# A change to a kernel

A Trainium2 kernel in raw Bass. Each change is traced through the code before it is run; then its result is given, and at the end why.

## The inputs

From the reference program:

~~~python
D_MODEL = 1024
BATCH = 1
SEQ = 256
DEPTH = 2
DEC_BATCH = 8
DEC_SEQ = 8
PAST_LEN = 2048
PAGE_SIZE = 128
N_EVEN = (DEPTH + 1) // 2
N_ODD = DEPTH // 2
NORM_EPS = 1e-6
MLA_HEADS = 8
MLA_NOPE = 64
MLA_ROPE = 32
MLA_V = 64
MLA_Q_RANK = 384
MLA_KV_RANK = 256
MLA_LAT = MLA_KV_RANK + MLA_ROPE
MLA_SCALE = (MLA_NOPE + MLA_ROPE) ** -0.5
ROPE_THETA = 10000.0
Q_BLOCK = 128
RWKV_HEADS = 8
RWKV_HEAD = 64
RWKV_DIM = RWKV_HEADS * RWKV_HEAD
RWKV_W_LORA = 64
RWKV_A_LORA = 64
RWKV_G_LORA = 128
RWKV_PROJ = 3 * RWKV_DIM + RWKV_W_LORA + RWKV_A_LORA + RWKV_G_LORA
RWKV_SPLITS = [RWKV_DIM, 2 * RWKV_DIM, 3 * RWKV_DIM, 3 * RWKV_DIM + RWKV_W_LORA, 3 * RWKV_DIM + RWKV_W_LORA + RWKV_A_LORA]
RWKV_LN_EPS = 64e-5
EVEN_IN = MLA_Q_RANK + MLA_LAT + RWKV_PROJ
EVEN_MIX = MLA_HEADS * MLA_V + RWKV_DIM
GLA_HEADS = 4
GLA_DK = 128
GLA_DV = 256
GLA_KDIM = GLA_HEADS * GLA_DK
GLA_VDIM = GLA_HEADS * GLA_DV
GLA_GATE_RANK = 16
GLA_GATE_NORM = 16.0
GLA_CHUNK = 64
D_FF = 2816
~~~

The reference program's inputs, by name, type and shape:

~~~text
x_prompt: float32 [1, 256, 1024]
x_sample: float32 [8, 8, 1024]
cache_mla: float32 [1, 160, 128, 288]
state_rwkv: float32 [1, 8, 8, 64, 64]
state_rwkv_shift: float32 [1, 8, 1792]
state_gla: float32 [1, 8, 4, 128, 256]
page_table: int32 [8, 16]
norm_mix_even: float32 [1, 1024]
norm_ffn_even: float32 [1, 1024]
w_in_even: float32 [1, 1024, 2464]
mla_q_norm: float32 [1, 384]
mla_kv_norm: float32 [1, 256]
mla_w_uq: float32 [1, 384, 768]
mla_w_uk: float32 [1, 256, 8, 64]
mla_w_uv: float32 [1, 256, 8, 64]
rwkv_mu: float32 [1, 1792]
rwkv_w0: float32 [1, 512]
rwkv_w2: float32 [1, 64, 512]
rwkv_a0: float32 [1, 512]
rwkv_a2: float32 [1, 64, 512]
rwkv_g2: float32 [1, 128, 512]
rwkv_k_k: float32 [1, 8, 64]
rwkv_k_a: float32 [1, 8, 64]
rwkv_r_k: float32 [1, 8, 64]
rwkv_ln_g: float32 [1, 8, 64]
rwkv_ln_b: float32 [1, 8, 64]
w_out_even: float32 [1, 1024, 1024]
ffn_w_gu_even: float32 [1, 1024, 5632]
ffn_w_down_even: float32 [1, 2816, 1024]
norm_mix_odd: float32 [1, 1024]
norm_ffn_odd: float32 [1, 1024]
w_in_odd: float32 [1, 1024, 3088]
gla_a2: float32 [1, 16, 512]
gla_ab: float32 [1, 512]
gla_norm: float32 [1, 4, 256]
w_out_odd: float32 [1, 1024, 1024]
moe_router: float32 [1, 1024, 8]
moe_w_gu: float32 [1, 8, 1024, 7168]
moe_w_down: float32 [1, 8, 3584, 1024]
final_norm: float32 [1024]
~~~

## The kernel

This version passes the check below. Parts that the changes do not touch are left out, as marked.

~~~python
from contextlib import ExitStack
import numpy as np
import concourse.bass as bass
from concourse import mybir
F32 = mybir.dt.float32
F32R = mybir.dt.float32r
I32 = mybir.dt.int32
ALU = mybir.AluOpType
ACT = mybir.ActivationFunctionType
AX_X = mybir.AxisListType.X
P = 128
D = 1024
DC = D // P
SEQ, NB, DS = 256, 8, 8
TOK = SEQ + NB * DS
TILES = [(0, P), (P, P), (2 * P, NB * DS)]
PAST, PAGE = 2048, 128
NPAGE = PAST // PAGE
H = 8
NOPE, ROPE, VD = 64, 32, 64
QR, KVR = 384, 256
LAT = KVR + ROPE
SCALE = float((NOPE + ROPE) ** -0.5)
# ... lines 24 to 28 left out
GH, DK, DV = 4, 128, 256
GRANK = 16
GK, GV = GH * DK, GH * DV
ODD_IN = 2 * GK + 2 * GV + GRANK
DFF, DFE = 2816, 3584
# ... lines 34 to 49 left out
def constants():
# ... lines 51 to 76 left out
    place = np.where(pos < SEQ, pos, PAST + (pos - SEQ) % DS).astype(np.float32)
    inv = (np.float32(10000.0) ** (-np.arange(0, ROPE, 2, dtype=np.float32) / np.float32(ROPE))).astype(np.float32)
# ... lines 79 to 81 left out
    rot = np.zeros((ROPE, ROPE))
    for a in range(16):
        rot[a + 16, a] = -1.0
        rot[a, a + 16] = 1.0
# ... lines 86 to 91 stand in the diff
    f["msel"] = ((i // DS) % 4 == np.arange(4)[None, :])
    f["before"] = (i < j)
# ... lines 94 to 100 left out
    f["part"] = np.broadcast_to((96.0 * (1 + c // 8))[None], (P, 24))
    f["expert"] = np.broadcast_to((c % 8)[None], (P, 24))
    f["jobno"] = np.broadcast_to(np.repeat(np.arange(8), 24)[None], (P, 192))
    cols, at, parts = {}, 0, []
# ... lines 105 to 112 left out
        self.sem, self.n = sem, 0
def done(eng, ins, sig):
    ins.then_inc(sig.sem, 1)
    sig.n += 1
    eng.wait_ge(sig.sem, sig.n)
    return sig.n
def model(nc, A, O):
    ctx = ExitStack()
    names = [0]
    layer_sems = []
    def sem(name):
        names[0] += 1
        layer_sems.append(nc.alloc_semaphore(f"{name}_{names[0]}"))
        return layer_sems[-1]
# ... lines 127 to 135 left out
    def sbuf(scope, name, shape, dt=F32):
        names[0] += 1
        return scope.enter_context(nc.sbuf_tensor(f"{name}_{names[0]}", shape, dt))
    with ctx:
        CC, _ = constants()
        consts = sbuf(ctx, "consts", [P, sum(n for _, n in CC.values())])
        def C(name, rows=P, lo=0, hi=None):
            at, n = CC[name]
            return consts[0:rows, at + lo:at + (n if hi is None else hi)]
# ... lines 145 to 180 left out
        at, r_ = 0, []
# ... lines 182 to 189 left out
        r_OH, r_tmp = (r_[n].rearrange("p (j c) -> p j c", j=8) for n in (1, 2))
        r_s24, r_g24, r_red, r_rms = r_[9], r_[10], r_[11], r_[12][:, 0:3]
# ... lines 192 to 198 stand in the diff
            done(v, ins, dve_order)
        def ac(s, ins):
# ... lines 201 to 203 left out
        def store(eng, dst, src):
            eng.dma_start(dst, src).then_inc(stored.sem, 16)
            stored.n += 16
        def load(eng, dst, src, sig):
            eng.dma_start(dst, src).then_inc(sig.sem, 16)
# ... lines 209 to 236 left out
        def rms_steps(name, src, chunks, gain, dst, width, eps=EPS, bank=7, scratch=None):
            sq_ready, sum_ready, var_ready, rstd_ready = (sem(f"{name}_{x}") for x in ("sq", "sum", "var", "rstd"))
# ... lines 239 to 262 left out
        def projection(name, w_dram, pieces, outs, src, norm=None):
            NS, NSP, NBK = 4, 3, 8
            with ExitStack() as st:
# ... lines 266 to 270 left out
                landed = [sem(f"{name}_landed{i}") for i in range(NS)]
# ... lines 272 to 277 left out
                def shape(n):
# ... lines 279 to 285 left out
                with nc.Block() as block:
# ... lines 287 to 305 left out
                    def _(v):
                        if norm:
                            norm[0](v)
                        for i in range(len(pieces)):
                            if i < 2:
                                part = slice(DC // 2 * i, DC // 2 * (i + 1))
# ... lines 312 to 338 left out
        with ExitStack() as ev:
# ... lines 340 to 345 left out
            with ExitStack() as ml:
# ... lines 347 to 356 left out
                with ExitStack() as st:
                    NS, NSP, NBK = 4, 3, 6
# ... lines 359 to 384 left out
                    with nc.Block() as block:
# ... lines 386 to 413 left out
                        def _(t):
                            t.wait_ge(ident_in, 16)
                            for g in range(6):
                                i, half = g // 2, g % 2
# ... lines 418 to 454 left out
                        def _(s):
# ... lines 456 to 460 left out
                            for g in range(0, 6, 2):
                                s.wait_ge(turned, g + 1)
                                i, half = g // 2, g % 2
# ... lines 464 to 491 left out
                        def _(v):
                            for g in range(1, 6, 2):
                                v.wait_ge(turned, g + 1)
                                i, half = g // 2, g % 2
# ... lines 496 to 501 left out
                            def x_part(k):
                                v.wait_ge(x_hi, k + 1)
                                v.scalar_tensor_tensor(out=xlo[:, k, :], in0=xT[:, k, :], scalar=gain[:, k:k + 1], in1=xhi[:, k, :].bitcast(F32),
                                                       op0=ALU.mult, op1=ALU.subtract).then_inc(x_split, 1)
                            def split_lo(i):
                                v.wait_ge(hi_ready, i + 1)
                                v.tensor_tensor(piece_view(wlo, i % NSP, i), piece_view(ring, i % NS, i), piece_view(whi, i % NSP, i).bitcast(F32),
                                                ALU.subtract).then_inc(split, 1)
# ... lines 510 to 525 left out
                            for i in range(2, len(pieces)):
                                split_lo(i)
                                take(i - 2)
                                if i == SUM2_AT - 1:
                                    v.wait_ge(taken, 6)
                                    v.tensor_tensor(sq[:, 0:3, :], qcT[:, :, :], qcT[:, :, :], ALU.mult)
                                    v.tensor_tensor(sq[:, 3:5, :], latT[:, :, :], latT[:, :, :], ALU.mult).then_inc(sq2_ready, 1)
                                for at, rs, dst, chunks, g in ((RSQ_AT, rsq, qcT, 3, "mla_q_norm"), (RSKV_AT, rskv, latT, 2, "mla_kv_norm")):
                                    if i == at:
                                        v.wait_ge(rt2_ready, 1)
                                        dv(v, v.reciprocal(rs, rs))
                                        for k in range(chunks):
                                            v.scalar_tensor_tensor(out=dst[:, k, :], in0=dst[:, k, :], scalar=V(g, k), in1=rs, op0=ALU.mult, op1=ALU.mult)
                            take(len(pieces) - 2)
                            take(len(pieces) - 1)
# ... lines 541 to 584 stand in the diff
                    with ExitStack() as st:
                        qnT = sbuf(st, "qnT", [P, 4, TOK])
                        ukT = sbuf(st, "ukT", [P, 4, KVR])
# ... lines 588 to 599 left out
                        tot = sbuf(st, "prompt_sum", [P, H, 2])
                        inv = sbuf(st, "prompt_inv", [P, H, 2])
                        q_rope = sbuf(st, "q_rope", [ROPE, NB, NQ])
# ... lines 603 to 606 left out
                        STEPS = H + 4
                        with nc.Block() as block:
# ... lines 609 to 616 stand in the diff
                                sp.wait_ge(q_low, 2)
                                for c in range(2):
                                    sp.dma_start(q_dram[4 * c:4 * c + 4].rearrange("c r q -> (c r) q"), qsl[c].rearrange("p b q -> p (b q)")).then_inc(q_stored, 16)
# ... lines 620 to 626 stand in the diff
                                g.wait_ge(r_dve, 1)
                                po(g, g.tensor_tensor(qpT[:, :, :], qpe, C("cos").rearrange("p (o t) -> p o t", o=1).to_broadcast([P, 2, TOK]), ALU.mult))
# ... lines 629 to 631 left out
                                g.wait_ge(l_act, H)
                                g.wait_ge(l_dve, H)
                                for c in range(2):
                                    g.tensor_copy(qsl[c].rearrange("p b (h t) -> p b h t", h=H),
                                                  qlT[:, c, :, SEQ:TOK].rearrange("p h (b t) -> p b h t", b=NB)).then_inc(q_low, 1)
# ... lines 637 to 646 left out
                            def _(t):
# ... lines 648 to 663 left out
                                t.matmul(ps[5][:, 0:TOK], C("krot", ROPE), kpe[:, :], start=True, stop=True).then_inc(k_full, 1)
# ... lines 665 to 685 left out
                                def scores(h):
                                    if h >= 3:
                                        t.wait_ge(p_exp, h - 2)
                                    for q0, k1, at in ((0, P, 0), (P, SEQ, P)):
                                        for c in range(3):
                                            rows = slice(ROPE * (h % 4), ROPE * (h % 4) + ROPE)
                                            if c < 2:
                                                t.matmul(ps[h % 3][:, at:at + k1], qlT[:, c, h, q0:q0 + P], latT[:, c, 0:k1], start=(c == 0), stop=False)
                                            else:
                                                mm = t.matmul(ps[h % 3][:, at:at + k1], qpT[rows, h // 4, q0:q0 + P], kroT[rows, 0:k1], start=False, stop=True,
                                                              tile_position=(ROPE * (h % 4), 0))
                                    mm.then_inc(p_score, 1)
                                def turn_probs(h):
                                    t.wait_ge(p_prob, h + 1)
                                    if h >= 2:
                                        t.wait_ge(p_col, h - 1)
                                    for n in range(3):
                                        mm = t.transpose(ps[3 + h % 2][:, n * P:(n + 1) * P], prow[:, h % NPR, n * P:(n + 1) * P], C("ident"))
                                    mm.then_inc(p_turn, 1)
                                def values(h):
                                    t.wait_ge(p_col, h + 1)
                                    if h:
                                        t.wait_ge(p_ol, h)
                                    for c in range(2):
                                        t.matmul(ps[5][:, c * SEQ:(c + 1) * SEQ], latK[:, 0, c * P:(c + 1) * P], pcol[:, h % 2, 0:SEQ], start=True, stop=False)
                                        mm = t.matmul(ps[5][:, c * SEQ + P:(c + 1) * SEQ], latK[:, 1, c * P:(c + 1) * P], pcol[:, h % 2, SEQ:384],
                                                      start=False, stop=True)
                                    mm.then_inc(p_val, 1)
# ... lines 714 to 744 left out
                            def _(s):
# ... lines 746 to 756 left out
                                for h in range(STEPS + 1):
                                    if h < H:
# ... lines 759 to 761 left out
                                        s.activation(prow[:, h % NPR, 0:P], ps[h % 3][:, 0:P], ACT.Exp, bias=ntop[:, h, 0:1], scale=SCALE,
                                                     accum_out=tot[:, h, 0:1])
                                        s.activation(prow[:, h % NPR, P:384], ps[h % 3][:, P:384], ACT.Exp, bias=ntop[:, h, 1:2], scale=SCALE,
                                                     accum_out=tot[:, h, 1:2]).then_inc(p_exp, 1)
# ... lines 766 to 776 left out
                            def _(v):
                                v.wait_ge(table_in.sem, 16)
                                v.tensor_scalar(table[:, :], table[:, :], 0, A["cache_mla"].shape[1] - 1, ALU.max, ALU.min).then_inc(table_ready, 1)
# ... lines 780 to 791 left out
                                v.tensor_tensor(kroT[:, :], kroT[:, :], ksw[:, :], ALU.add).then_inc(kro_ready, 1)
# ... lines 793 to 800 left out
                                v.tensor_copy(q_rope[:, :, :].rearrange("p b (h t) -> p b h t", h=H),
                                              ps[7][0:ROPE, :].rearrange("p (h b t) -> p b h t", h=H, b=NB)).then_inc(q_turned, 1)
                                for h in range(STEPS + 1):
# ... lines 804 to 809 left out
                                    if h < H:
                                        v.wait_ge(p_score, h + 1)
                                        bank = ps[h % 3]
                                        diag = bank[:, :].rearrange("p (n k) -> p n k", n=4)[:, 0:3:2, :]
                                        dv(v, v.tensor_tensor(diag, diag, C("causal").rearrange("p (o k) -> p o k", o=1).to_broadcast([P, 2, P]), ALU.add))
                                        v.tensor_reduce(top[:, h, 0:1], bank[:, 0:P], AX_X, ALU.max)
                                        dv(v, v.tensor_reduce(top[:, h, 1:2], bank[:, P:384], AX_X, ALU.max))
                                        v.tensor_scalar(ntop[:, h, :], top[:, h, :], -SCALE, None, ALU.mult).then_inc(p_top, 1)
                                    if 0 <= h - 1 < H:
                                        o = h - 1
                                        v.wait_ge(p_exp, o + 1)
# ... lines 821 to 938 stand in the diff
                                        h = 2 * pr_ + x
                                        mm = t.matmul(ps[4][64 * x:64 * x + 64, pr_ * 64:(pr_ + 1) * 64], uv[:, c, h * VD:(h + 1) * VD], olS[:, c, h, :],
                                                      start=(c == 0), stop=(c == 1))
# ... lines 942 to 1005 stand in the diff
                bF = sbuf(rk, "bF", [P, 4, TOK])
                kF = sbuf(rk, "kF", [P, 4, TOK])
# ... lines 1008 to 1015 left out
                with ExitStack() as st:
# ... lines 1017 to 1030 left out
                    (sh_full, lr_full, lr_ready, mixed, st_full, st_free, tg_ready, lo_full, lo_act, sq_ready,
                     kk_full, kk_var, kk_root, rn_ready, rx_ready, bc_full, kk_ready, ex_in, ex_out, bo_ready, bo_full, b_ready, k_ready, bks_ready, bonus_ready,
                     v_full, v_taken, row_full, row_act, ar_ready) = (sem(x) for x in (
# ... lines 1034 to 1043 left out
                    X = sbuf(inv, "X", [P, 3, RH, RC])
# ... lines 1045 to 1236 left out
                                        t.matmul(ps[7][64:128, cols], vT[:, c, lo:lo + r], C("ident"), start=True, stop=True, tile_position=(0, 64))
# ... lines 1238 to 1296 left out
                                            mm = t.matmul(ps[6][64 * q:64 * q + 64, cols], bks[:, q, c, :], C("ident"), start=True, stop=True, tile_position=(0, 64 * q))
# ... lines 1298 to 1390 left out
                                    t.matmul(ps[N_BANK[pr]][hs, b * RD:(b + 1) * RD], S0T[:, b, pr, :], C("ident")[:, hs], start=True, stop=False, tile_position=(0, hs.start))
# ... lines 1392 to 1557 left out
        with ExitStack() as od:
            FC, GU, KG, HALF = DFF // P, DFF // 256, DC // 2, 2048
# ... lines 1560 to 1589 left out
            with ExitStack() as st:
                NS, NSP = 4, 3
# ... lines 1592 to 2092 left out
            with ExitStack() as st:
                NS, NSP = 4, 3
# ... lines 2095 to 2614 left out
                            last = v.tensor_tensor(r_over[:, q * NE:(q + 1) * NE], r_cnt, C("part")[:, q * NE:(q + 1) * NE], ALU.is_gt)
# ... lines 2616 to 2636 left out
                                v.tensor_tensor(r_s24[0:r, q * NE:(q + 1) * NE], slotno[0:r, i, 0:NE], C("part", r)[:, q * NE:(q + 1) * NE], ALU.subtract)
# ... lines 2638 to 2747 left out
def kernel(**inputs):
# ... lines 2749 to 2751 left out
    arrays, A, O = {}, {}, {}
# ... lines 2753 to 2755 left out
        A[name] = nc.dram_tensor(f"in_{name}", a.shape, mybir.dt.from_np(a.dtype), kind="ExternalInput").ap()
    for name, shape in _OUTS:
        O[name] = nc.dram_tensor(f"out_{name}", shape, F32, kind="ExternalOutput").ap()
# ... lines 2759 to 2761 left out
~~~

## The check

Each version is built for the chip and then run in the instruction-level simulator with its race detector on. The run must end, and the outputs must be finite and agree with the reference within bounds. A version can fail by a data race, a semaphore race, a deadlock, NaN or inf, wrong values, a read of memory that it has not written, or a refusal by the build. The simulator fills memory that was never written with NaN and refuses most reads of bytes that still belong to an earlier tile. The race detector takes semaphore waits and drains, with what follows from them, as order. Queue order serves between TensorE's matmuls and transposes, except in the row-tile case below; on another engine it does not order a compute instruction's write after an earlier compute instruction's read, whatever the distance. It also counts as data races, when nothing orders them, two engines on one PSUM bank and 32-partition quadrant, reads included; two matmuls from different row tiles of one tiling mode into one bank and quadrant; and two Pool instructions in which different Q7 cores both read or both write the same 16 partitions, the cores being counted from each operand's start partition. A wait on an engine's compute instruction covers its earlier compute instructions. Most reads of SBUF or PSUM bytes last written under another tensor's name are refused, padding included.

## Change 1, to the kernel above

~~~diff
--- before.py
+++ after.py
@@ -86,6 +86,8 @@
     f["rot4"] = np.kron(np.eye(4), rot)
     for name, block in (("krep", np.eye(ROPE)), ("krot", rot)):
         f[name] = np.concatenate([np.tile(block, (1, 4)), np.zeros((P - ROPE, P))], 0)
+    f["swap"] = (j == (i + 64) % P)
+    f["both"] = f["ident"] | f["swap"]
     bsel = np.zeros((P, NB))
     bsel[:] = (i % 64 // DS == np.arange(NB)[None, :])
     f["bsel"] = bsel
@@ -192,7 +194,8 @@
         mixers = ctx.enter_context(ExitStack())
         hT = sbuf(mixers, "hT", [P, DC, TOK])
         mixT = sbuf(mixers, "mixT", [P, DC, TOK])
-        ps = [ctx.enter_context(nc.psum_tensor(f"bank{b}", [P, 512], F32)) for b in range(8)]
+        banks = ctx.enter_context(nc.psum_tensor("bank", [P, 8, 512], F32))
+        ps = [banks[:, b, :] for b in range(8)]
         dve_order, act_order, pool_order, stored = (Signal(ctx.enter_context(nc.semaphore(x))) for x in (
             "dve_order", "act_order", "pool_order", "stored"))
         def dv(v, ins):
@@ -541,44 +544,38 @@
                 pages01 = sbuf(ml, "pages01", [P, 2, NPAGE, LAT])
                 pgT = sbuf(ml, "pgT", [P, 2, NPAGE, KVR])
                 page_in = [[sem(f"page_in{b}_{q}") for q in range(4)] for b in range(4)]
-                last_in_pool = [sem(f"last_pages_in{b}") for b in range(4)]
                 flat_hT = hT[:, :, :].rearrange("p c t -> p (c t)")
                 NQ, CB = H * DS, LAT // 32
-                qrep = flat_hT[:, 0:CB * 2 * NQ].rearrange("p (c q) -> p c q", c=CB)
-                pgR = flat_hT[:, CB * 2 * NQ:CB * 2 * NQ + 2 * NPAGE * ROPE].rearrange("p (x n r) -> p x n r", x=2, n=NPAGE)
+                qrep = flat_hT[:, 0:2 * CB * NQ].rearrange("p (b c q) -> p b c q", b=2, c=CB)
+                pgR = flat_hT[:, 2 * CB * NQ:2 * CB * NQ + 2 * NPAGE * ROPE].rearrange("p (b n r) -> p b n r", b=2, n=NPAGE)
                 olS = mixT[:, 4:8, :].rearrange("p c t -> p (c t)")[:, 0:2 * H * 64].rearrange("p (c h q) -> p c h q", c=2, h=H)
                 qsl = [qcT[:, :, :].rearrange("p c t -> p (c t)")[:, 0:512].rearrange("p (b q) -> p b q", b=NB), qhigh[:, :, :]]
                 q_dram = nc.dram_tensor("q_rows_dram", [CB, 32, NB * NQ], F32).ap()
-                q_in, q_in_pool = sem("q_in"), sem("q_in_pool")
-                def load_queries(eng, pair, landed):
+                q_in, q_in_pool = [sem(f"q_in_{x}") for x in ("first", "second")], [sem(f"q_in_pool_{x}") for x in ("even", "odd")]
+                def load_queries(eng, b, landed):
                     for g in range(4):
-                        eng.dma_start(qrep[32 * g:32 * g + 32, :, :], q_dram[:, :, 2 * NQ * pair:2 * NQ * (pair + 1)].rearrange("c r q -> r c q")).then_inc(landed, 16)
-                def page_rows(engine, pair, quads):
+                        eng.dma_start(qrep[32 * g:32 * g + 32, b % 2, :, :], q_dram[:, :, NQ * b:NQ * (b + 1)].rearrange("c r q -> r c q")).then_inc(landed, 16)
+                def page_rows(b, quads):
                     rows = {}
                     for quad in quads:
-                        for x in range(2):
-                            at = (2 * pair + x) * NPAGE + 4 * quad
-                            _, rows[quad, x] = nc.values_load_multi_w_load_instructions(
-                                table[0:1, at:at + 4], engines=(engine,), min_val=0, max_val=A["cache_mla"].shape[1] - 1,
-                                skip_runtime_bounds_check_because="VectorE has clamped the table to the pool")
+                        at = b * NPAGE + 4 * quad
+                        _, rows[quad] = nc.values_load_multi_w_load_instructions(
+                            table[0:1, at:at + 4], engines=(mybir.EngineType.SP,), min_val=0, max_val=A["cache_mla"].shape[1] - 1,
+                            skip_runtime_bounds_check_because="VectorE has clamped the table to the pool")
                     return rows
-                def load_pages(eng, pair, dst, rows, landed=page_in):
-                    for quad, x in rows:
+                def load_pages(sp, b, dst, rows):
+                    for quad in rows:
                         for n in range(4):
-                            eng.dma_start(dst[:, x, 4 * quad + n, :], A["cache_mla"][0, bass.ds(rows[quad, x][n], 1)].rearrange("o p c -> (o p) c"))\
-                              .then_inc(landed[(2 * pair + x) % 4][quad], 16)
-                QUARTERS = [(quad, x) for quad in range(4) for x in range(2)]
-                NT = len(QUARTERS) + 2
-                def turn(v, pair, rows, e):
-                    quad, x = QUARTERS[e] if e < len(QUARTERS) else (3, e - len(QUARTERS))
-                    if quad == 3 and pair:
-                        v.wait_ge(last_in_pool[(2 * pair + x) % 4], 64 * ((pair + 1) // 2))
-                    else:
-                        v.wait_ge(page_in[(2 * pair + x) % 4][quad], 64 * (pair // 2 + 1))
-                    if e < len(QUARTERS):
+                            sp.dma_start(dst[:, 4 * quad + n, :], A["cache_mla"][0, bass.ds(rows[quad][n], 1)].rearrange("o p c -> (o p) c"))\
+                              .then_inc(page_in[b % 4][quad], 16)
+                QUADS, NT = (0, 2, 1, 3), 5
+                def turn(v, b, pages, e):
+                    quad = QUADS[min(e, 3)]
+                    v.wait_ge(page_in[b % 4][quad], 64 * (b // 4 + 1))
+                    if e < 4:
                         four = slice(4 * quad, 4 * quad + 4)
-                        return v.transpose(pgT[:, x, four, :], rows[:, x, four, 0:KVR])
-                    return v.transpose(pgR[:, x, :, :], rows[:, x, :, KVR:LAT])
+                        return v.transpose(pgT[:, b % 2, four, :], pages[:, four, 0:KVR])
+                    return v.transpose(pgR[:, b % 2, :, :], pages[:, :, KVR:LAT])
                 with ExitStack() as qs:
                     qlT = sbuf(qs, "qlT", [P, 2, H, TOK])
                     qpT = sbuf(qs, "qpT", [P, 2, TOK])
@@ -609,8 +606,8 @@
                             @block.sync
                             def _(sp):
                                 sp.wait_ge(table_ready, 1)
-                                for quad in range(4):
-                                    load_pages(sp, 0, pages01, page_rows(mybir.EngineType.SP, 0, (quad,)))
+                                for b in range(2):
+                                    load_pages(sp, b, pages01[:, b], page_rows(b, QUADS))
                                 sp.wait_ge(lk_ready, 3)
                                 store(sp, O["new_mla_prompt"][0, 0].rearrange("(t p) c -> p t c", p=P), latK[:, 0:2, :])
                                 store(sp, O["new_mla_sample"][0].rearrange("b t c -> (b t) c"), latK[0:64, 2, :])
@@ -620,7 +617,8 @@
                                 sp.wait_ge(q_turned, 2)
                                 sp.dma_start(q_dram[CB - 1], q_rope[:, :, :].rearrange("p b q -> p (b q)")).then_inc(q_stored, 16)
                                 sp.wait_ge(q_stored, 48)
-                                load_queries(sp, 0, q_in)
+                                for b in range(2):
+                                    load_queries(sp, b, q_in[b])
                             @block.gpsimd
                             def _(g):
                                 g.wait_ge(r_act, 1)
@@ -821,118 +819,129 @@
                                         dv(v, v.reciprocal(inv[:, o, :], tot[:, o, :]))
                                         v.tensor_scalar(prow[:, o % NPR, 0:P], prow[:, o % NPR, 0:P], inv[:, o, 0:1], None, ALU.mult)
                                         v.tensor_scalar(prow[:, o % NPR, P:384], prow[:, o % NPR, P:384], inv[:, o, 1:2], None, ALU.mult).then_inc(p_prob, 1)
-                                    if h < NT:
-                                        turn(v, 0, pages01, h)
+                                    if h < 2 * NT:
+                                        turn(v, h // NT, pages01[:, h // NT], h % NT)
                 with ExitStack() as st:
                     pages23 = sbuf(st, "pages23", [P, 2, NPAGE, LAT])
-                    pairs = [pages01, pages23]
-                    Prow = mw[:, 0:NPAGE * P + 64]
-                    pr = mw[:, NPAGE * P + 64:NPAGE * P + 64 + (NPAGE + 1) * 2 * NQ].rearrange("p (n q) -> p n q", n=NPAGE + 1)
+                    pages = [pages01[:, 0], pages01[:, 1], pages23[:, 0], pages23[:, 1]]
+                    HALF = NPAGE // 2
+                    Prow = mw[:, 0:HALF * P]
+                    pad = mw[0:NQ, HALF * P:HALF * P + 2 * NQ].rearrange("p (b k) -> p b k", b=2)
+                    pr = mw[:, HALF * P + 2 * NQ:3 * HALF * P + 2 * NQ].rearrange("p (b i q) -> p b i q", b=2, i=HALF)
+                    prnew = mw[0:NQ, 3 * HALF * P + 2 * NQ:3 * HALF * P + 4 * NQ].rearrange("p (b q) -> p b q", b=2)
                     orow = mixT[:, 4:8, :].rearrange("p c t -> p (c t)")[:, 2 * H * 64:2 * H * 64 + KVR]
-                    small = sbuf(st, "srows", [P, 8 + 5 + 5 + 3 + 4])
-                    snew, mx, esum, m1, rsum = small[:, 0:8], small[:, 8:13], small[:, 13:18], small[:, 18:21], small[:, 21:25]
-                    (s_full, mx_ready, ex_ready, pt_full, pt_taken, v_half, v_full, sum_ready, o_ready, ot_full, ol_ready, zeroed, pg_turned, ov_full) = (
-                        sem(x) for x in ("sscore_full", "smax_ready", "sexp_ready", "probs_turned", "probs_taken", "values_half", "values_full",
-                                         "ssum_ready", "orow_ready", "orow_turned", "olat_ready", "newkeys_zeroed", "pages_turned", "ov_full"))
-                    NPAIR = NB // 2
-                    def acc(p):
-                        return ps[4 + p % 2]
+                    small = sbuf(st, "srows", [P, 8 + 2 + 8 * NB])
+                    snew, mx2 = small[0:NQ, 0:8], small[:, 8:10]
+                    mrow, bias, gap, part, total, weight = (small[:, 10 + NB * n:10 + NB * (n + 1)] for n in range(6))
+                    esum = small[:, 10 + 6 * NB:10 + 8 * NB].rearrange("p (b o) -> p b o", o=2)
+                    BIG, SMALL, VAL = banks[:, 0:4, 0:256], ps[6], ps[7]
+                    (s_full, mx_ready, ex_ready, pt_full, pt_taken, new_full, new_taken, other_full, gap_ready, part_ready, total_ready, both_full, weight_ready,
+                     v_half, v_full, o_ready, ot_full, ol_ready, zeroed, pg_turned, ov_full) = (
+                        sem(x) for x in ("sscore_full", "smax_ready", "sexp_ready", "probs_turned", "probs_taken", "newprobs_turned", "newprobs_taken",
+                                         "other_max_full", "max_gap_ready", "part_ready", "part_total_ready", "both_totals_full", "weight_ready",
+                                         "values_half", "values_full", "orow_ready", "orow_turned", "olat_ready", "newkeys_zeroed", "pages_turned", "ov_full"))
                     with nc.Block() as block:
                         @block.sync
                         def _(sp):
-                            for p in range(1, NPAIR):
-                                rows = page_rows(mybir.EngineType.SP, p, (0, 1))
-                                if p >= 2:
-                                    sp.wait_ge(v_half, p - 1)
-                                load_pages(sp, p, pairs[p % 2], rows)
-                                rows = page_rows(mybir.EngineType.SP, p, (2,))
-                                if p >= 2:
-                                    sp.wait_ge(v_full, p - 1)
-                                load_pages(sp, p, pairs[p % 2], rows)
+                            for b in range(2, NB):
+                                rows = page_rows(b, QUADS)
+                                if b >= 4:
+                                    sp.wait_ge(v_half, b - 3)
+                                load_pages(sp, b, pages[b % 4], {q: rows[q] for q in QUADS[0:2]})
+                                if b >= 4:
+                                    sp.wait_ge(v_full, b - 3)
+                                load_pages(sp, b, pages[b % 4], {q: rows[q] for q in QUADS[2:4]})
                             sp.wait_ge(stored.sem, stored.n)
                         @block.gpsimd
                         def _(g):
-                            for p in range(NPAIR):
-                                if p:
-                                    g.wait_ge(pt_full, 5 * p)
-                                g.memset(Prow[:, NPAGE * P:NPAGE * P + 64], 0.0).then_inc(zeroed, 1)
-                                if p + 1 < NPAIR:
-                                    rows = page_rows(mybir.EngineType.Pool, p + 1, (3,))
-                                    if p:
-                                        g.wait_ge(v_full, p)
-                                    load_pages(g, p + 1, pairs[(p + 1) % 2], rows, [{3: x} for x in last_in_pool])
-                                    g.wait_ge(s_full, 5 * p + 5)
-                                    load_queries(g, p + 1, q_in_pool)
+                            for b in range(NB):
+                                if b >= 2:
+                                    g.wait_ge(new_full, b - 1)
+                                g.memset(pad[:, b % 2, :], 0.0).then_inc(zeroed, 1)
+                                if b + 2 < NB:
+                                    g.wait_ge(s_full, b + 1)
+                                    load_queries(g, b + 2, q_in_pool[b % 2])
                         @block.tensor
                         def _(t):
-                            def scores(p):
-                                t.wait_ge(q_in if p == 0 else q_in_pool, 64 * max(p, 1))
-                                if p:
-                                    t.wait_ge(pg_turned, NT * p)
-                                    t.wait_ge(pt_taken, 5 * p)
+                            def scores(b):
+                                t.wait_ge(q_in[b] if b < 2 else q_in_pool[b % 2], 64 * max(b // 2, 1))
+                                if b >= 2:
+                                    t.wait_ge(pg_turned, NT * (b - 1))
+                                t.wait_ge(ex_ready, b)
                                 for c in range(CB):
-                                    for k in range(4):
-                                        rows = slice(32 * k, 32 * k + 32)
-                                        for x in range(2):
-                                            keys = pgT[rows, x, :, 32 * c:32 * c + 32] if c < CB - 1 else pgR[rows, x, :, :]
-                                            mm = t.matmul(ps[k][64 * x:64 * x + 64, :].rearrange("p (n i) -> p n i", n=NPAGE), qrep[rows, c, NQ * x:NQ * x + NQ], keys,
-                                                          start=(c == 0), stop=(c == CB - 1), tile_position=(32 * k, 64 * x))
-                                        if c == CB - 1:
-                                            mm.then_inc(s_full, 1)
+                                    for half in range(2):
+                                        few = slice(HALF * half, HALF * half + HALF)
+                                        for k in range(4):
+                                            rows = slice(32 * k, 32 * k + 32)
+                                            keys = pgT[rows, b % 2, few, 32 * c:32 * c + 32] if c < CB - 1 else pgR[rows, b % 2, few, :]
+                                            t.matmul(ps[k][64 * half:64 * half + 64, 0:256].rearrange("p (i r) -> p i r", i=HALF), qrep[rows, b % 2, c, :], keys,
+                                                     start=(c == 0), stop=(c == CB - 1), tile_position=(32 * k, 64 * half))
+                                new = slice(SEQ + b * DS, SEQ + (b + 1) * DS)
                                 for c in range(3):
-                                    for x in range(2):
-                                        b = 2 * p + x
-                                        new = slice(SEQ + b * DS, SEQ + (b + 1) * DS)
-                                        mm = t.matmul(ps[6][64 * x:64 * x + 64, 0:DS], qsl[c][:, b, :] if c < 2 else qrep[0:ROPE, CB - 1, NQ * x:NQ * x + NQ],
-                                                      latT[:, c, new] if c < 2 else kroT[0:ROPE, new], start=(c == 0), stop=(c == 2))
+                                    mm = t.matmul(ps[3][0:64, 256:256 + DS], qsl[c][:, b, :] if c < 2 else qrep[0:ROPE, b % 2, CB - 1, :],
+                                                  latT[:, c, new] if c < 2 else kroT[0:ROPE, new], start=(c == 0), stop=(c == 2))
                                 mm.then_inc(s_full, 1)
-                            def turn_probs(p):
-                                t.wait_ge(ex_ready, p + 1)
-                                for n in range(NPAGE):
-                                    mm = t.transpose(ps[n // 4][:, (n % 4) * P:(n % 4 + 1) * P], Prow[:, n * P:(n + 1) * P], C("ident"))
-                                    if n % 4 == 3:
+                            def turn_probs(b):
+                                t.wait_ge(ex_ready, b + 1)
+                                t.wait_ge(pt_taken, 2 * b)
+                                for i in range(HALF):
+                                    mm = t.transpose(ps[4 + i // 4][:, (i % 4) * P:(i % 4 + 1) * P], Prow[:, i * P:(i + 1) * P], C("ident"))
+                                    if i % 4 == 3:
                                         mm.then_inc(pt_full, 1)
-                                t.transpose(ps[6][0:64, 384:512], Prow[:, NPAGE * P:NPAGE * P + 64], C("ident")).then_inc(pt_full, 1)
-                            def values(p, quad):
-                                t.wait_ge(pt_taken, 5 * p + quad + 1)
-                                if quad == 0 and p >= 2:
-                                    t.wait_ge(o_ready, p - 1)
-                                for n in range(4 * quad, 4 * quad + 4):
-                                    for x in range(2):
-                                        mm = t.matmul(acc(p)[64 * x:64 * x + 64, 0:KVR], pr[:, n, NQ * x:NQ * x + NQ], pairs[p % 2][:, x, n, 0:KVR],
-                                                      start=(n == 0), stop=False)
-                                if quad == 1:
+                            def other_max(b):
+                                if b >= 2:
+                                    t.wait_ge(ol_ready, b - 1)
+                                else:
+                                    t.wait_ge(weight_ready, b)
+                                t.matmul(SMALL[:, 128:129], C("swap"), mrow[:, b:b + 1], start=True, stop=True).then_inc(other_full, 1)
+                            def turn_new(b):
+                                t.wait_ge(gap_ready, b + 1)
+                                t.transpose(SMALL[0:NQ, 192:192 + NQ], pad[:, b % 2, :], C("ident", NQ, 0, NQ)).then_inc(new_full, 1)
+                            def both_totals(b):
+                                t.wait_ge(total_ready, b + 1)
+                                t.wait_ge(new_taken, b + 1)
+                                t.matmul(SMALL[:, 129:130], C("both"), total[:, b:b + 1], start=True, stop=True).then_inc(both_full, 1)
+                            def values(b, quads):
+                                t.wait_ge(pt_taken, 2 * b + quads + 1)
+                                if quads == 0:
+                                    t.wait_ge(o_ready, b)
+                                for i in range(4 * quads, 4 * quads + 4):
+                                    for half in range(2):
+                                        mm = t.matmul(VAL[64 * half:64 * half + 64, 0:KVR], pr[:, b % 2, i, NQ * half:NQ * half + NQ],
+                                                      pages[b % 4][:, HALF * half + i, 0:KVR], start=(i == 0), stop=(half == 1 and i == HALF - 1))
+                                if quads == 0:
                                     mm.then_inc(v_half, 1)
-                            def new_values(p):
-                                t.wait_ge(pt_taken, 5 * p + 5)
-                                for x in range(2):
-                                    mm = t.matmul(acc(p)[64 * x:64 * x + 64, 0:KVR], pr[0:64, NPAGE, NQ * x:NQ * x + NQ], latK[0:64, 2, 0:KVR], start=False, stop=True)
-                                mm.then_inc(v_full, 1)
-                            def turn_out(p):
-                                t.wait_ge(o_ready, p + 1)
-                                if p:
-                                    t.wait_ge(ol_ready, p)
+                            def new_values(b):
+                                t.wait_ge(new_taken, b + 1)
+                                t.matmul(VAL[0:64, 0:KVR], prnew[:, b % 2, :], latK[0:NQ, 2, 0:KVR], start=False, stop=True).then_inc(v_full, 1)
+                            def turn_out(b):
+                                t.wait_ge(o_ready, b + 1)
+                                t.wait_ge(weight_ready, min(b + 2, NB))
+                                t.wait_ge(ol_ready, b)
                                 for c in range(2):
-                                    mm = t.transpose(ps[7][:, c * P:(c + 1) * P], orow[:, c * P:(c + 1) * P], C("ident"))
+                                    mm = t.matmul(SMALL[:, NQ * c:NQ * c + NQ], orow[:, c * P:(c + 1) * P], C("both")[:, 0:NQ], start=True, stop=True)
                                 mm.then_inc(ot_full, 1)
                             scores(0)
-                            for p in range(NPAIR):
-                                if p:
-                                    values(p - 1, 2)
-                                    values(p - 1, 3)
-                                    new_values(p - 1)
-                                turn_probs(p)
-                                if p:
-                                    turn_out(p - 1)
-                                values(p, 0)
-                                values(p, 1)
-                                if p + 1 < NPAIR:
-                                    scores(p + 1)
-                            values(NPAIR - 1, 2)
-                            values(NPAIR - 1, 3)
-                            new_values(NPAIR - 1)
-                            turn_out(NPAIR - 1)
-                            t.wait_ge(ol_ready, NPAIR)
+                            for b in range(NB):
+                                if b + 1 < NB:
+                                    scores(b + 1)
+                                if b >= 2:
+                                    turn_out(b - 2)
+                                turn_probs(b)
+                                other_max(b)
+                                if b:
+                                    values(b - 1, 0)
+                                turn_new(b)
+                                if b:
+                                    values(b - 1, 1)
+                                    new_values(b - 1)
+                                both_totals(b)
+                            turn_out(NB - 2)
+                            values(NB - 1, 0)
+                            values(NB - 1, 1)
+                            new_values(NB - 1)
+                            turn_out(NB - 1)
+                            t.wait_ge(ol_ready, NB)
                             for pr_ in range(4):
                                 for c in range(2):
                                     for x in range(2):
@@ -942,64 +951,72 @@
                             mm.then_inc(ov_full, 1)
                         @block.vector
                         def _(v):
-                            for p in range(NPAIR):
-                                for k in range(4):
-                                    v.wait_ge(s_full, 5 * p + k + 1)
-                                    v.tensor_reduce(mx[:, k:k + 1], ps[k][:, :], AX_X, ALU.max)
-                                v.wait_ge(s_full, 5 * p + 5)
-                                dv(v, v.tensor_tensor(snew, ps[6][:, 0:DS], C("own"), ALU.add))
-                                dv(v, v.tensor_reduce(mx[:, 4:5], snew, AX_X, ALU.max))
-                                dv(v, v.tensor_reduce(m1[:, 1:2], mx, AX_X, ALU.max))
-                                v.tensor_scalar(m1[:, 0:1], m1[:, 1:2], -SCALE, None, ALU.mult).then_inc(mx_ready, 1)
-                                for e in range(NT) if p + 1 < NPAIR else ():
-                                    turn(v, p + 1, pairs[(p + 1) % 2], e).then_inc(pg_turned, 1)
-                                    if e == 3:
-                                        v.wait_ge(ex_ready, p + 1)
-                                        dv(v, v.tensor_reduce(m1[:, 2:3], esum, AX_X, ALU.add))
-                                        v.reciprocal(rsum[:, p:p + 1], m1[:, 2:3]).then_inc(sum_ready, 1)
-                            v.wait_ge(ex_ready, NPAIR)
-                            dv(v, v.tensor_reduce(m1[:, 2:3], esum, AX_X, ALU.add))
-                            v.reciprocal(rsum[:, NPAIR - 1:NPAIR], m1[:, 2:3]).then_inc(sum_ready, 1)
+                            def maximum(b):
+                                v.wait_ge(s_full, b + 1)
+                                v.tensor_reduce(mx2[:, 0:1], BIG, mybir.AxisListType.XY, ALU.max)
+                                dv(v, v.tensor_tensor(snew, ps[3][0:64, 256:256 + DS], C("own", NQ), ALU.add))
+                                dv(v, v.tensor_reduce(mx2[0:NQ, 1:2], snew, AX_X, ALU.max))
+                                dv(v, v.tensor_reduce(mrow[:, b:b + 1], mx2, AX_X, ALU.max))
+                                v.tensor_scalar(bias[:, b:b + 1], mrow[:, b:b + 1], -SCALE, None, ALU.mult).then_inc(mx_ready, 1)
+                            def turns(b, es):
+                                for e in es if b < NB else ():
+                                    turn(v, b, pages[b % 4], e).then_inc(pg_turned, 1)
+                            v.memset(mx2[:, 1:2], -3.0e38)
+                            dv(v, v.memset(esum[:, :, :], 0.0))
+                            maximum(0)
+                            for b in range(NB):
+                                turns(b + 2, (0, 1))
+                                if b + 1 < NB:
+                                    maximum(b + 1)
+                                v.wait_ge(other_full, b + 1)
+                                v.scalar_tensor_tensor(out=gap[:, b:b + 1], in0=SMALL[:, 128:129], scalar=mrow[:, b:b + 1], in1=mrow[:, b:b + 1],
+                                                       op0=ALU.max, op1=ALU.subtract).then_inc(gap_ready, 1)
+                                turns(b + 2, (2,))
+                                v.wait_ge(part_ready, b + 1)
+                                v.scalar_tensor_tensor(out=total[:, b:b + 1], in0=esum[:, b, 0:1], scalar=esum[:, b, 1:2], in1=part[:, b:b + 1],
+                                                       op0=ALU.add, op1=ALU.mult).then_inc(total_ready, 1)
+                                turns(b + 2, (3, 4))
+                                v.wait_ge(both_full, b + 1)
+                                dv(v, v.reciprocal(weight[:, b:b + 1], SMALL[:, 129:130]))
+                                v.tensor_tensor(weight[:, b:b + 1], weight[:, b:b + 1], part[:, b:b + 1], ALU.mult).then_inc(weight_ready, 1)
                             v.wait_ge(ov_full, 1)
                             dv(v, v.tensor_copy(mixT[:, 0:4, SEQ:TOK], ps[4][:, 0:256].rearrange("p (g t) -> p g t", g=4)))
                         @block.scalar
                         def _(s):
-                            def out_row(p):
-                                s.wait_ge(sum_ready, p + 1)
-                                s.wait_ge(v_full, p + 1)
-                                s.activation(orow, acc(p)[:, 0:KVR], ACT.Copy, scale=rsum[:, p:p + 1]).then_inc(o_ready, 1)
-                            def out_cols(p):
-                                s.wait_ge(ot_full, p + 1)
-                                for c in range(2):
-                                    last = s.activation(olS[:, c, :, 2 * p * DS:(2 * p + 2) * DS].rearrange("p h (x q) -> p h x q", x=2),
-                                                        ps[7][:, c * P:(c + 1) * P].rearrange("p (x h q) -> p h x q", x=2, h=H), ACT.Copy)
-                                last.then_inc(ol_ready, 1)
-                            for p in range(NPAIR):
-                                s.wait_ge(mx_ready, p + 1)
-                                s.wait_ge(zeroed, p + 1)
-                                if p:
-                                    s.wait_ge(pt_full, 5 * p)
-                                for k in range(4):
-                                    s.activation(Prow[:, 0:NPAGE * P].rearrange("p (n k i) -> p n k i", n=NPAGE, k=4)[:, :, k, :],
-                                                 ps[k][:, :].rearrange("p (n i) -> p n i", n=NPAGE), ACT.Exp, bias=m1[:, 0:1], scale=SCALE,
-                                                 accum_out=esum[:, k:k + 1])
-                                for x in range(2):
-                                    rows = slice(64 * x, 64 * x + 64)
-                                    at = NPAGE * P + (2 * p + x) * DS
-                                    last = s.activation(Prow[rows, at:at + DS], snew[rows, :], ACT.Exp, bias=m1[rows, 0:1], scale=SCALE,
-                                                        accum_out=esum[rows, 4:5])
-                                last.then_inc(ex_ready, 1)
-                                if p:
-                                    out_row(p - 1)
-                                for k in range(4):
-                                    s.wait_ge(pt_full, 5 * p + k + 1)
-                                    s.activation(pr[:, 4 * k:4 * k + 4, :], ps[k][:, :].rearrange("p (n q) -> p n q", n=4), ACT.Copy).then_inc(pt_taken, 1)
-                                s.wait_ge(pt_full, 5 * p + 5)
-                                s.activation(pr[0:64, NPAGE, :], ps[6][0:64, 384:512], ACT.Copy).then_inc(pt_taken, 1)
-                                if p:
-                                    out_cols(p - 1)
-                            out_row(NPAIR - 1)
-                            out_cols(NPAIR - 1)
+                            def exponentials(b):
+                                s.wait_ge(mx_ready, b + 1)
+                                s.wait_ge(pt_full, 2 * b)
+                                s.wait_ge(zeroed, b + 1)
+                                s.activation(Prow.rearrange("p (i k r) -> p k i r", i=HALF, k=4), BIG.rearrange("p k (i r) -> p k i r", i=HALF), ACT.Exp,
+                                             bias=bias[:, b:b + 1], scale=SCALE, accum_out=esum[:, b, 0:1])
+                                s.activation(pad[:, b % 2, b * DS:(b + 1) * DS], snew, ACT.Exp, bias=bias[0:NQ, b:b + 1], scale=SCALE,
+                                             accum_out=esum[0:NQ, b, 1:2]).then_inc(ex_ready, 1)
+                            def out_row(b):
+                                s.wait_ge(weight_ready, b + 1)
+                                s.wait_ge(v_full, b + 1)
+                                s.activation(orow, VAL[:, 0:KVR], ACT.Copy, scale=weight[:, b:b + 1]).then_inc(o_ready, 1)
+                            def out_cols(b):
+                                s.wait_ge(ot_full, b + 1)
+                                s.activation(olS[:, :, :, b * DS:(b + 1) * DS], SMALL[:, 0:2 * NQ].rearrange("p (c h q) -> p c h q", c=2, h=H), ACT.Copy)\
+                                 .then_inc(ol_ready, 1)
+                            exponentials(0)
+                            for b in range(NB):
+                                if b >= 2:
+                                    out_cols(b - 2)
+                                for k in range(2):
+                                    s.wait_ge(pt_full, 2 * b + k + 1)
+                                    s.activation(pr[:, b % 2, 4 * k:4 * k + 4, :], ps[4 + k][:, :].rearrange("p (n q) -> p n q", n=4), ACT.Copy).then_inc(pt_taken, 1)
+                                if b + 1 < NB:
+                                    exponentials(b + 1)
+                                s.wait_ge(gap_ready, b + 1)
+                                s.activation(part[:, b:b + 1], gap[:, b:b + 1], ACT.Exp, scale=-SCALE).then_inc(part_ready, 1)
+                                s.wait_ge(new_full, b + 1)
+                                s.activation(prnew[:, b % 2, :], SMALL[0:NQ, 192:192 + NQ], ACT.Copy).then_inc(new_taken, 1)
+                                if b:
+                                    out_row(b - 1)
+                            out_cols(NB - 2)
+                            out_row(NB - 1)
+                            out_cols(NB - 1)
             next_part()
             AR = hT[:, :, :].rearrange("p (c a) t -> p c a t", a=2)
             with ExitStack() as rk:
~~~

### Trace

1. Hunks in order.
   - Constants: adds `swap` and `both`, 128 columns each.
   - PSUM: one tensor `banks` [128, 8, 512], with `ps[b]` as views.
   - Setup: `qrep` and `pgR` re-cut by request, `load_queries`, `page_rows`, `load_pages` and `turn` take one request `b`, `last_in_pool` goes, and `q_in`/`q_in_pool` become pairs.
   - First block: SP loads requests 0 and 1, and VectorE does `2 * NT` = 10 turns.
   - Second block: eight one-request steps. Pages 0-7 go to partitions 0-63, pages 8-15 to 64-127. Banks 0-3 hold scores, 4-5 turned probabilities, 6 `SMALL`, 7 `VAL`. Eight of its semaphores are new.

2. Extents. `qrep` takes 2·9·64 = 1152 columns and `pgR` 1024, 2176 in all of hT's 2560. `Prow` is mw 0:1024, `pad` 1024:1152, `pr` 1152:3200 (2·8·128), `prnew` 3200:3328; the old layout reached 4288. `small` is 10 + 64 = 74 columns, with `esum` at 58:74. Growth is about 1.2 KB per partition and the total cannot be formed. `f["ident"] | f["swap"]` needs a boolean `ident`; that line is left out. Views of `banks` start on whole 2 KiB banks.

3. Layout. Block transposes put latent 32c+j of key 32k+r at partition 32k+j. The score matmul for k and half writes `ps[k][64*half:64*half+64, 0:256]` as (page i, r). `Prow` is (i k r), so page i's 128 keys come out in order. Turned page i has keys on partitions and (half, query) on columns. `values` pairs it with `pages[b % 4][:, HALF * half + i, 0:KVR]`: right pages.

4. Softmax halves. The lower half also sees the new keys. `mx2[:, 1:2]` is -3.0e38 everywhere, then overwritten on rows 0-63. `swap` brings the other half's maximum, gap = max(other, mine) - mine ≥ 0, part = exp(-SCALE·gap), total = (e0 + e1)·part, and `both` sums the halves. `esum` column 1 is zero on the upper rows by memset, so nothing unwritten enters. weight = part / total is what each half needs. `turn_out` multiplies by `both[:, 0:64]`, giving orow[q] + orow[q+64]. The arithmetic matches.

5. Are the accumulation bits safe in bank 3? The new-key group writes `ps[3][0:64, 256:264]` with `start=(c == 0)`. By the Trainium skill's page on PSUM, that clears bits over the bank on quadrants 0-1, not data. The page-score groups there have already issued c = 8, so nothing later accumulates. In bank 7 the two halves start in different quadrants.

6. Do row tiles collide in bank 3? Row tile 96 writes quadrants 0-1 of it. The new-key c = 2 matmul has K = 32 from row 0, no explicit position, and the same bank and quadrants. Two K = 128 matmuls (c = 0, 1) stand between. These span every row and are of another tiling mode, so each step of the chain is between modes, where queue order holds. The prompt scores mix K = 128 and K = 32 in one bank in this way. What remains open is whether the checker follows the chain. This is the narrowest place.

7. Banks 0-3, other engines. `scores(b)` waits `ex_ready` ≥ b, so exp(b-1) has read them, and that followed `mx_ready`, so VectorE has too. `maximum(b+1)` waits `s_full` ≥ b+2, after exp(b), hence `snew` is free. Inside `maximum`, each `dv` wait orders the next dependent instruction. A reduce over [4, 256] across banks and an exp with three free dimensions are legal reads.

8. Bank 6, b = 2.
   - `turn_out(0)` waits `weight_ready` ≥ 2, so VectorE has read column 129 of step 1.
   - ScalarE reads after `ot_full`, and `other_max(2)` waits `ol_ready` ≥ 1.
   - VectorE reads column 128, and `turn_new(2)` waits `gap_ready` ≥ 3.
   - ScalarE reads 192:256, and `both_totals(2)` waits `new_taken` ≥ 3.
   - For b = 0, 1, `other_max` waits `weight_ready` ≥ b. At the tail `turn_out(6)` needs `weight_ready` 8 and `turn_out(7)` `ol_ready` 7.

   No two engines meet there.

9. Banks 4, 5, 7. `turn_probs(b)` waits `pt_taken` ≥ 2b. `values(b, 0)` waits `o_ready` ≥ b, and `out_row(b)` waits `v_full` ≥ b+1. `orow` is rewritten after `out_cols(b-1)` has waited `ot_full` ≥ b. Slot `b % 2` of `pr` is rewritten after `turn_probs(b+2)`, queued behind `values(b, 1)`. The final use of bank 4 follows `ol_ready` 8.

10. Pages. Request b ≥ 4 reloads quads 0 and 2 after `v_half` ≥ b-3; `values(b-4, 0)` used i = 0..3 of both halves, exactly those quads. The rest wait for `v_full` ≥ b-3. VectorE's turn of b-4 preceded its scores, through `pg_turned` for b-4 ≥ 2; requests 0 and 1 were turned in the first block. Waits on `page_in[b % 4]` are 64, then 128, and the second increments start only after the first wait passed. No semaphore race.

11. Queries and pad. q_in[0], q_in[1] wait 64; pool slots wait 64, 128, 192 for b = 2, 4, 6. Reload b+2 follows `s_full` ≥ b+1, and its increments come after the previous wait. `pad` slot b is cleared after `new_full` ≥ b-1, and exp(b) waits `zeroed` ≥ b+1. VectorE overwrites pgT slot `b % 2` after `maximum(b)`, so scores(b) are done.

12. Deadlock, b = 1. PE: `scores(2)` needs `pg_turned` 5 (end of VectorE trip 0), `ex_ready` 2 and queries 2. ScalarE gave exp(1) in trip 0 from `mx_ready` 2 and `zeroed` 2. VectorE then does `maximum(2)`; ScalarE needs `pt_full` 4, issued next by PE, then exp(2), part, `prnew`, and `out_row(0)` after `new_values(0)`. All are issued before their waiters block. Last trip: `turn_out(5)` needs `weight_ready` 7, `other_max(7)` needs `ol_ready` 6 from the head of ScalarE's trip 7. The tail alternates `turn_out(6)`, `out_cols(6)`, `out_row(7)`, `turn_out(7)`. It ends.

13. Weighing. No certain fault stands. The riskiest new access is the K = 32 new-key matmul in bank 3 after row tile 96; the two full-height matmuls between them close it. Unseen lines on space and on `ident` leave a small build risk. The forecast is a pass.

Verdict before the run: it passes the check (chance of passing: 71 in 100).

### Result

The version failed with a data race.

~~~text
PsumBankConflict: PSUM bank conflict (core 0): PE WRITE(bank) and the earlier PE WRITE(bank) both use PSUM bank 3, partitions 0-31, and nothing orders them: the earlier instruction is PE instruction #769 and engine PE is only synchronized with PE instructions through #701. PSUM collision: two Tensor Engine matmuls from different row tiles (stationary operands at SBUF partitions 96 and 0, tiling mode 32x64) write the same PSUM bank quadrant (partitions 0-63 and 0-63) without ordering. The PE array runs different row tiles of one tiling mode concurrently; on trn2 this is NRT error 1004 (PSUM_COLLISION) at 4 or more fp32 columns per matmul and silently wrong sums at 1-2 columns.
Prior Instruction I-2578 :  PE Matmult out=[dt.float32@bank_set+1536:[[4096, 64], [1, 256]]] in=[dt.float32@hT_25_set+246912:[[2560, 32], [1, 256]], dt.float32@hT_25_set+246272:[[2560, 32], [1, 64]]] start_tensor_calc=False stop_tensor_calc=True tile_size=(32, 64) tile_position=(96, 0) 
Current Instruction I-2585 :  PE Matmult out=[dt.float32@bank_set+1792:[[4096, 64], [1, 8]]] in=[dt.float32@kroT_33_set+256:[[320, 32], [1, 8]], dt.float32@hT_25_set+512:[[2560, 32], [1, 64]]] start_tensor_calc=False stop_tensor_calc=True tile_size=(32, 64) tile_position=(0, 0)  update:S[sscore_full_143]++1
~~~

## Trying a fix

The message sets the earlier write I-2578, row tile 96 into bank 3 columns 0-255, against I-2585, row tile 0 into columns 256-263, both in mode 32x64 on partitions 0-63. In `scores`, `rows` for k = 3 starts at 96 and writes `ps[3]`; the new-key group then goes to `ps[3][0:64, 256:256 + DS]`, and its c = 2 operands start at partition 0. Change 1 moved that group there from `ps[6]`. Step 6 of the trace saw the pair but took the two K = 128 matmuls between as order; the detector does not chain through them. The repair can keep bank 3 to row tile 96. Bank 0 serves: there k = 0 already uses row tile 0, and columns 256-263 are free. VectorE must read them there. Bank 6 would need new waits.

~~~diff
--- before.py
+++ after.py
@@ -879,5 +879,5 @@
                                 new = slice(SEQ + b * DS, SEQ + (b + 1) * DS)
                                 for c in range(3):
-                                    mm = t.matmul(ps[3][0:64, 256:256 + DS], qsl[c][:, b, :] if c < 2 else qrep[0:ROPE, b % 2, CB - 1, :],
+                                    mm = t.matmul(ps[0][0:64, 256:256 + DS], qsl[c][:, b, :] if c < 2 else qrep[0:ROPE, b % 2, CB - 1, :],
                                                   latT[:, c, new] if c < 2 else kroT[0:ROPE, new], start=(c == 0), stop=(c == 2))
                                 mm.then_inc(s_full, 1)
@@ -955,5 +955,5 @@
                                 v.wait_ge(s_full, b + 1)
                                 v.tensor_reduce(mx2[:, 0:1], BIG, mybir.AxisListType.XY, ALU.max)
-                                dv(v, v.tensor_tensor(snew, ps[3][0:64, 256:256 + DS], C("own", NQ), ALU.add))
+                                dv(v, v.tensor_tensor(snew, ps[0][0:64, 256:256 + DS], C("own", NQ), ALU.add))
                                 dv(v, v.tensor_reduce(mx2[0:NQ, 1:2], snew, AX_X, ALU.max))
                                 dv(v, v.tensor_reduce(mrow[:, b:b + 1], mx2, AX_X, ALU.max))
~~~

Bank 0, quadrants 0-1, then sees only row tile 0 in mode 32x64, besides the full-height matmuls. The new group starts after the page groups of that bank have stopped, so clearing the bits harms nothing. Reads still wait for `s_full`, and the next `scores` waits for `ex_ready`; no count or space changes. The run stopped at the first `scores` of the block, so a later fault may have been hidden, though the waits for banks 4 to 7 hold when recounted. Chance of passing: 82 in 100.

The patched version passed the check.

The pass shows that the check accepts the new-key scores in bank 0, and, as it now ran to its end, that no second fault that it reports was hidden; the patched version was not run on a chip. The patch cures the fault: two row tiles no longer meet in the bank. It adds no wait, gives up no overlap and keeps every part of the change.

## Why change 1 failed

By the stated check, queue order serves between TensorE's matmuls and transposes except between two matmuls from different row tiles of one tiling mode into one bank and quadrant, so disjoint columns and matmuls issued between do not help. Before the change the new-key product had `ps[6]`, apart from the page scores. The Trainium skill's page on PSUM gives error 1004 for such a pair at 4 or more columns. Whether the two full-height matmuls would keep this pair apart on a chip was not run.

The trace in hindsight. Step 6 went wrong. It leaned on "queue order holds" through the full-height matmuls, an exemption that the check does not grant: only a wait or a drain orders such a pair. The step left open whether the checker follows the chain; step 13 then counted it as closed by those two matmuls.

Its precedent was also weak. In the prompt scores one head uses a single row tile `ROPE * (h % 4)`. Heads `h` and `h + 3` share bank `ps[h % 3]` with different row tiles, but `t.wait_ge(p_exp, h - 2)` stands between them. `scores(b)` has no wait after its opening ones.

The patched version needs no matmul between as order, since the new keys' row tile is the one that `k` = 0 already uses in its bank.

To carry over. When a small product moves into a PSUM bank shared with row-tiled matmuls, compare the row tile, tile size and quadrants of every writer; if two row tiles of one mode meet there, look for a semaphore wait or a drain between them and do not count matmuls issued between them as order.
